# A change to a kernel

A Trainium2 kernel in raw Bass. Each change is traced through the code before it is run; then its result is given, and at the end why.

## The inputs

From the reference program:

~~~python
D_MODEL = 1024
BATCH = 1
SEQ = 1024
DEPTH = 1
D_MIX = D_MODEL
C_CONV = D_MIX // 4
C_POOL = D_MIX // 4
C_ATTN = D_MIX - C_CONV - C_POOL
DIFF_HEADS = 4
DIFF_HEAD_DIM = C_ATTN // (2 * DIFF_HEADS)
CONV_WIDTH = 31
POOL_WINDOWS = (2, 4, 8, 16)
POOL_GROUP = C_POOL // len(POOL_WINDOWS)
N_IN = 2 * C_CONV + C_POOL + 3 * C_ATTN
N_EXPERT_GROUPS = 4
EXPERTS_PER_GROUP = 4
N_EXPERTS = N_EXPERT_GROUPS * EXPERTS_PER_GROUP
D_EXPERT = D_MODEL // 4
MOE_TOP_K = 2
ATTN_BLOCK = 128
NORM_EPS = 1e-6
DEPTH_2 = 2
PLE_DIM = 256
EPS = 1e-6
MLA_HEADS = 4
MLA_Q_RANK = 384
MLA_KV_RANK = 256
MLA_NOPE = 128
MLA_ROPE = 64
MLA_V = 128
MLA_WIDTH = MLA_HEADS * MLA_V
ROPE_THETA = 10000.0
Q_BLOCK = 128
GLA_HEADS = 4
GLA_DK = 64
GLA_DV = 128
GLA_WIDTH = GLA_HEADS * GLA_DV
GLA_GATE_RANK = 16
GLA_TAU = 16.0
GLA_CHUNK = 64
D_MIX_2 = MLA_WIDTH + GLA_WIDTH
D_IN = sum(IN_SPLITS)
_drawn_inputs = setup_inputs
def setup_inputs(seed=0):
    out = dict(first_inputs(seed))
    for name, value in second_inputs(seed + 1).items():
        if name != "x":
            out[name + "_2"] = value
    return out
def setup_inputs(seed=0):
    import zlib
    import numpy as np
    out = dict(_drawn_inputs(seed))
    spreads = {}
    factors = {'conv_b': 3.333,
     'conv_ln_g': 4.686,
     'conv_ln_b': 5.549,
     'conv_pw_b': 3.004,
     'pool_scale': 4.021,
     'q_norm_g': 4.034,
     'k_norm_g': 3.552,
     'attn_sub_norm_g': 2.822,
     'router_g_b': 7.978,
     'router_e_b': 8.0,
     'ln_mix_2': 3.304,
     'mla_q_norm_2': 8.0,
     'mla_kv_norm_2': 8.0,
     'gla_b_gate_fwd_2': 4.463,
     'gla_b_gate_bwd_2': 4.271,
     'gla_out_norm_2': 6.697,
     'ple_norm_2': 8.0,
     'final_norm_2': 2.791}
    for name, (base, spread) in spreads.items():
        noise = np.random.default_rng([zlib.crc32(name.encode()), seed]).standard_normal(out[name].shape)
        drawn = base * np.exp(spread * noise) if base else spread * noise
        out[name] = __import__('jax').numpy.asarray(drawn.astype(out[name].dtype))
    for name, factor in factors.items():
        out[name] = (out[name] * factor).astype(out[name].dtype)
    return out
~~~

## The kernel

This version passes the check below. Parts that the changes do not touch are left out, as marked.

~~~python
from contextlib import ExitStack
import numpy as np
import concourse.bass as bass
from concourse import mybir
F32 = mybir.dt.float32
F32R = mybir.dt.float32r
I32 = mybir.dt.int32
U32 = mybir.dt.uint32
ALU = mybir.AluOpType
ACT = mybir.ActivationFunctionType
AX = mybir.AxisListType
ds = bass.ds
P = 128
S = 1024
D = 1024
NT = S // P
KD = D // P
HALF = 512
# ... lines 19 to 22 left out
DH = 64
# ... lines 24 to 31 left out
LAYERS = 2
C_CQ, C_CKV, C_KR, C_GA, C_GQ, C_GK, C_GV, C_LR, C_GG = 0, 384, 640, 704, 1216, 1472, 1728, 2240, 2272
CH = 64
NCH = S // CH
# ... lines 36 to 39 left out
L_MIX, L_PLE, L_QN, L_KVN, L_GB, L_GO = 0, 8, 16, 19, 21, 25
# ... lines 41 to 64 left out
def settle(eng, semaphore):
    eng.sem_inc(semaphore, 1)
def accumulate(pe, o, pairs):
    last = len(pairs) - 1
    for i, (l, r) in enumerate(pairs):
        mm = pe.matmul(o, l, r, start=(i == 0), stop=(i == last))
    return mm
def accumulate_split(pe, o, parts, before=None):
    last = len(parts) - 1
    for i, (lh, ll, rh, rl) in enumerate(parts):
        if before is not None:
            before(i)
        pe.matmul(o, lh, rh, start=(i == 0), stop=False)
        pe.matmul(o, lh, rl, start=False, stop=False)
        mm = pe.matmul(o, ll, rh, start=False, stop=(i == last))
    return mm
def program(nc, A, out, UPTO=99, dbg=None):
    ctx = ExitStack()
    with ctx:
        def sb(name, shape, dt=F32):
            return ctx.enter_context(nc.sbuf_tensor(name, shape, dt))
        def sem(name):
            return ctx.enter_context(nc.semaphore(name))
        def sems(name, n):
            return [sem(f"{name}{i}") for i in range(n)]
        big = -(-nc.sbuf_base // 32) * 32
        H = sb("H", [P, NT, D])
        HT = sb("HT", [P, KD, S])
        MIX = sb("MIX", [P, KD, S])
# ... lines 94 to 99 stand in the diff
        WTr = nc.alloc_sbuf_tensor_at("WT_lo", [P, 2, KD, HALF], F32R, offset=big + 3 * row + 4 * 4 * KD * P)
        X_at = big + 3 * row + 4 * 4 * KD * P + 4 * 2 * KD * HALF
        WF_at, WT_at = big + 3 * row, big + 3 * row + 4 * 4 * KD * P
        WFr = nc.alloc_sbuf_tensor_at("WF_lo", [P, 4, KD, P], F32R, offset=WF_at)
        wb_hi = nc.alloc_sbuf_tensor_at("WB_hi", [P, 3, KD, P], F32R, offset=X_at)
# ... lines 105 to 111 stand in the diff
        ident = sb("ident", [P, P])
        ones = sb("ones", [P, P])
        vec1 = sb("vec1", [P, NV1])
        vec2 = sb("vec2", [P, LAYERS + 1, NV2])
        vl = sb("vl", [P, NV2])
        kc = sb("kc", [P, NK])
        eps = sb("eps", [P, 1])
        mhalf = sb("mhalf", [P, 8])
# ... lines 120 to 131 stand in the diff
            return ps[:, b, at:at + n]
# ... lines 133 to 138 stand in the diff
        HTf = HT[:, :, :].rearrange("p k t -> p (k t)")
        MXf = MIX[:, :, :].rearrange("p k t -> p (k t)")
        WTf = WT[:, :, :, :].rearrange("p s k n -> p (s k n)")
        WFf = WF[:, :, :, :].rearrange("p s k n -> p (s k n)")
        def slot(flat, i, n=1):
            return flat[:, i * S:(i + n) * S]
        u_pad = Hf[:, 0:2108].rearrange("p (c t) -> p c t", c=2)
        y_cv = Hf[:, 2108:4156].rearrange("p (c t) -> p c t", c=2)
        sq_cv = Hf[:, 0:2048].rearrange("p (c t) -> p c t", c=2)
# ... lines 148 to 152 left out
        r_cv = MXf[:, 0:1024]
# ... lines 154 to 162 left out
        on = xn[:, 0, 0:384].rearrange("p (b q) -> p b q", b=3)
# ... lines 164 to 214 left out
        hg = MXf[:, 4096:6144].rearrange("p (b n) -> p b n", b=2)
        hgT = MXf[:, 6144:8192].rearrange("p (b k n) -> p b k n", b=2, k=KD)
# ... lines 217 to 240 stand in the diff
        rtmp = WFf[0:64, 1280:1792]
        p_tok = slot(WFf, 0, 2).rearrange("p (t c) -> p t c", t=NT)
        wpp = slot(WFf, 2, 2).rearrange("p (c n) -> p c n", c=2)
        pT = slot(X, 4, 2).rearrange("p (c t) -> p c t", c=2)
# ... lines 245 to 251 stand in the diff
        for pair in range(2):
            UNITS += [("gq", pair, C_GQ + pair * P, P), ("gk", pair, C_GK + pair * P, P)]
# ... lines 254 to 257 left out
        NU = len(UNITS)
        UI = {(k, i): u for u, (k, i, _, _) in enumerate(UNITS)}
        W_DMAS = [2 if k == "kl" else 1 for k, _, _, _ in UNITS]
        W_SOFAR = [sum(W_DMAS[v] for v in range(u % 2, u + 1, 2)) for u in range(NU)]
        W_LAYER = [sum(W_DMAS[s::2]) for s in range(2)]
        FILLS = [("p", 0, j) for j in range(8)]
# ... lines 264 to 274 left out
        n_tp, n_ht = sem("n_tp"), sem("n_ht")
        pool_chain, dve_chain, act_chain = sem("pool_chain"), sem("dve_chain"), sem("act_chain")
        b_w, b_ready, b_evac = sems("b_w", 3), sem("b_ready"), sems("b_evac", 2)
        p_ready = sem("p_ready")
        c_w, c_ready, c_evac = sems("c_w", 2), sem("c_ready"), sem("c_evac")
# ... lines 280 to 287 stand in the diff
            sem(n) for n in ("qz_ready", "s_ready", "s_max", "s_neg", "e_ready", "a_ready", "t_ready", "at_evac",
                             "o_ready", "o_cp", "o_n", "ot_ready", "ot_evac", "qz_zero"))
        wo_w, wo_ready, wo_evac = sems("wo_w", 2), sem("wo_ready"), sem("wo_evac")
        xn_st = sems("xn_st", 2)
# ... lines 292 to 297 left out
        m_tab, m_tok, m_dst = sem("m_tab"), sem("m_tok"), sem("m_dst")
        m_xt, m_ht, m_gu, m_sg, m_act, m_at, m_aT, m_dn, m_y = (
            sem(n) for n in ("m_xt", "m_ht", "m_gu", "m_sg", "m_act", "m_at", "m_aT", "m_dn", "m_y"))
        h_in = sem("h_in")
        comb = sem("comb")
# ... lines 303 to 308 stand in the diff
        for h in range(4):
# ... lines 310 to 317 left out
        l_ms, l_r, l_c = sem("l_ms"), sem("l_r"), sem("l_c")
        wh_ready, wl_ready, mx_hi, mx_lo = sem("wh_ready"), sem("wl_ready"), sem("mx_hi"), sem("mx_lo")
        uw, f_ready, f_evac = sems("uw", 2), sem("f_ready"), sems("f_evac", 2)
# ... lines 321 to 327 stand in the diff
            if t < NT:
                act.wait_ge(*ready(t))
                if squares is None:
                    act.wait_ge(n_tp, N * NT + (t + 1))
# ... lines 332 to 340 left out
        def nt_pool(pool, chain, N, scale=False):
# ... lines 342 to 350 left out
        def nt_pe(pe, N, t):
            pe.wait_ge(n_xn, N * NT + (t + 1))
            pe.wait_ge(n_ht, N * NT + (t + 1))
            for c in range(KD):
                tp = pe.transpose(bank(2 + 2 * (t % 2) + c // 4, P, (c % 4) * P), xn[:, t % 2, c * P:(c + 1) * P], ident[:, :])
            tp.then_inc(n_tp, 1)
        def nt_dve(dve, N, t, gain, to=HT):
            dve.wait_ge(n_tp, N * NT + (t + 3))
            for c in range(2):
                g = gain[:, 4 * c:4 * c + 4].unsqueeze(2).to_broadcast([P, 4, P])
                o = dve.tensor_tensor(to[:, 4 * c:4 * c + 4, t * P:(t + 1) * P], quads(2 + 2 * (t % 2) + c), g, ALU.mult)
            o.then_inc(n_ht, 1)
        def ht_ready(N, tiles=NT):
            return N * NT + (2 + tiles)
# ... lines 365 to 426 left out
        def layers(eng, layer):
            if UPTO < 90:
                layer(0)
            else:
                with eng.Fori(0, LAYERS) as L:
# ... lines 432 to 437 stand in the diff
            eng.drain().then_inc(dbgsem, 1)
        def locals_():
# ... lines 440 to 442 left out
        def _(sp):
# ... lines 444 to 543 left out
            def layer(L):
# ... lines 545 to 552 left out
                for u, (kind, i, c0, n) in enumerate(UNITS):
                    if u >= 2:
# ... lines 555 to 560 stand in the diff
                        up_weights(0)
                    if kind == "kl":
                        for to, c, m in ((0, C_KR, 64), (64, C_LR, 32)):
                            sp.dma_start(WF[:, 1 - u % 2, :, to:to + m], win[:, :, c:c + m]).then_inc(u_w[u % 2], 16)
# ... lines 565 to 577 stand in the diff
                    sp.wait_ge(f_ready, L * NF + FI[("p", h - 2, 7)] + 1)
                    up_weights(h)
                sp.wait_ge(f_ready, L * NF + FI[("v", 6, 0)] + 1)
                sp.dma_start(WT[:, 1, :, :], A["w_out_2"][ds(L, 1), :, HALF:D].rearrange("a (k p) c -> p (a k) c", p=P)).then_inc(wo_w[1], 16)
# ... lines 582 to 604 left out
        def _(pool):
# ... lines 606 to 626 left out
            for c in range(2):
# ... lines 628 to 635 left out
                for lo, ww in ((0, wA), (64, wB)):
# ... lines 637 to 641 left out
                    last = pool.tensor_tensor(pp[r, 2 * PADP:W0], ww[r, 2 * PADP:W0], pp[r, 2 * PADP:W0], ALU.subtract)
# ... lines 643 to 736 left out
            def layer(L):
# ... lines 738 to 754 stand in the diff
                pool.memset(HT[64:P, 5, :], 0.0).then_inc(hz_ready, 1)
# ... lines 756 to 764 left out
        def _(act):
# ... lines 766 to 812 left out
            for c in range(2):
                for half in range(2):
                    n = 2 * c + half
# ... lines 816 to 834 stand in the diff
                act.activation(MIX[:, m, half * HALF:(half + 1) * HALF], bank(n), ACT.Identity, bias=vec1[:, V_PB + m:V_PB + m + 1]).then_inc(pw_evac, 1)
# ... lines 836 to 896 left out
            def expert_act(i, o):
# ... lines 898 to 907 left out
                if has(i, o - 1):
                    act.wait_ge(m_dn, t)
                    wait_past(act, m_sc[p], i * 16 + 16 * ((o - 1) // 2))
                    act.activation(yb[:, p, :], psf[:, 6 * HALF:8 * HALF], ACT.Copy).then_inc(m_y, 1)
# ... lines 912 to 914 left out
            for half in range(2):
# ... lines 916 to 926 stand in the diff
                        hs = slice(half * HALF, (half + 1) * HALF)
                        act.wait_ge(u_ready, L * 2 * NU + 2 * u + half + 1)
# ... lines 929 to 946 left out
                        if kind in ("cq", "ckv"):
                            if (kind, i) == ("cq", 0):
                                act.wait_ge(*gla(L, "q", 3))
                            if (kind, i) == ("ckv", 0):
                                act.wait_ge(hz_ready, L * 2 + 1)
                            if (kind, i) == ("ckv", 1):
                                act.wait_ge(*gla(L, "done", 3))
                            to, sq = (c_q, sq_q) if kind == "cq" else (c_kv, sq_kv)
# ... lines 955 to 960 stand in the diff
                        act.wait_ge(*gla(L, "k", h - 1))
                    for half in range(2):
                        hs, bias = slice(half * HALF, (half + 1) * HALF), vl[:, L_GB + h:L_GB + h + 1]
# ... lines 964 to 968 left out
                def exps(h):
# ... lines 970 to 974 left out
                    act.activation(la, la, ACT.Exp, scale=1 / 16.0)
                    act.activation(cum, cum, ACT.Exp, scale=1 / 16.0)
# ... lines 977 to 990 stand in the diff
                    if h >= 1:
# ... lines 992 to 1051 left out
                for g in range(STEPS):
# ... lines 1053 to 1063 left out
                    if 1 <= g <= 4 * NT:
                        q = g - 1
                        G = q // 4
# ... lines 1067 to 1103 left out
                for u in range(2 * NT):
# ... lines 1105 to 1107 left out
                    if 2 <= u < 6:
                        weights_hi(3, 2 * (u - 2))
# ... lines 1110 to 1115 stand in the diff
            if UPTO < 90:
                return finish_debug(act)
        @block.tensor
        def _(pe):
# ... lines 1120 to 1159 left out
            for c in range(2):
                for half in range(2):
# ... lines 1162 to 1176 stand in the diff
            pe.wait_ge(pw_evac, 4)
            for g in range(NB + 5):
# ... lines 1179 to 1294 left out
            for t in range(NT - 1):
                nt_pe(pe, 2, t)
            def layer(L):
# ... lines 1298 to 1320 stand in the diff
                        pe.wait_ge(*gla(L, "kvc", h - 1))
                    for half in range(2):
                        mm = pe.matmul(bank(2 + half), wgs[:, h, :], lrz[:, half * HALF:(half + 1) * HALF], start=True, stop=True)
                    mm.then_inc(g_pe, 1)
                def inner(h):
# ... lines 1326 to 1335 stand in the diff
                    for t in range(NT):
                        tp = pe.transpose(bank(6 + t // 4, P, (t % 4) * P), la[:, t * P:(t + 1) * P], ident[:, :])
                    tp.then_inc(g_pe, 1)
# ... lines 1339 to 1349 stand in the diff
                    for t in range(NT):
                        ts = slice(t * P, (t + 1) * P)
                        mm = accumulate(pe, bank(6 + t // 4, P, (t % 4) * P), [(gv[h % 2][:, ts], Af[:, ts]), (gv[h % 2][:, ts], Ab[:, ts]),
# ... lines 1353 to 1391 left out
                def fill(f):
# ... lines 1393 to 1408 left out
                    else:
                        G = h
# ... lines 1411 to 1457 left out
                for n in range(2):
                    pe.wait_ge(wl_ready, L * 4 * KD + W_1 + (n + 1) * KD)
                    for t in range(NT):
# ... lines 1461 to 1467 stand in the diff
                        if u >= NT + 2 and UPTO > 13:
                            nt_pe(pe, L * 2 + 3, t - 2)
                    if n == 0:
                        pe.wait_ge(p_in, L * 32 + 32)
                        for b in range(4):
                            for t in range(4):
                                tp = pe.transpose(bank(2 + b, P, t * P), p_tok[:, 4 * (b % 2) + t, (b // 2) * P:(b // 2 + 1) * P], ident[:, :])
# ... lines 1475 to 1479 left out
                for n in range(2):
                    pe.wait_ge(wl_ready, L * 4 * KD + W_1 + (n + 3) * KD)
                    for t in range(NT):
# ... lines 1483 to 1489 stand in the diff
                        accumulate(pe, bank(6 + u % 2), [(pT[:, c, t * P:(t + 1) * P], wpp[:, c, n * HALF:(n + 1) * HALF]) for c in range(2)]).then_inc(pg_ready, 1)
# ... lines 1491 to 1498 left out
        def _(dve):
# ... lines 1500 to 1550 left out
            for n in range(2 * NT + 2):
# ... lines 1552 to 1570 left out
                if n >= 2:
# ... lines 1572 to 1574 left out
                    dve.tensor_scalar(to[:, :, (q % NT) * P:(q % NT + 1) * P], quads(2 + q % 2), vec1[:, gc:gc + 1], None, ALU.mult).then_inc(c_tev, 1)
            convolve(TAPS)
# ... lines 1577 to 1593 stand in the diff
            dve.wait_ge(idready, 4)
# ... lines 1595 to 1757 left out
            for t in range(NT):
                dve.wait_ge(x_in[t], 64)
                dve.tensor_tensor(H[:, t, :], H[:, t, :], y_tok[0][t], ALU.add).then_inc(comb, 1)
# ... lines 1761 to 1769 stand in the diff
            dve.wait_ge(iotas, 3)
# ... lines 1771 to 1774 left out
            def layer(L):
                hc = Chain(dve, dve_chain, L * (PER or 0) + base)
# ... lines 1777 to 1783 stand in the diff
                def gate(h):
# ... lines 1785 to 1793 left out
                    dve.tensor_tensor(chunks(gt), cc, refs.unsqueeze(2).to_broadcast([P, NCH, CH]), ALU.subtract)
# ... lines 1795 to 1806 stand in the diff
                    for par, to in ((0, q_even), (1, q_odd)):
                        v = lambda a: a.rearrange("p (t c i) -> p t c i", t=NT, c=2)[:, :, par, :]
                        o = dve.tensor_tensor(v(to), v(cum), v(q), ALU.mult)
# ... lines 1810 to 1815 stand in the diff
                            o = dve.copy_predicated(to[:, b * HALF:(b + 1) * HALF].rearrange("p (t i) -> p t i", t=4),
                                                    mask.bitcast(U32).unsqueeze(1).to_broadcast([P, 4, P]), quads(2 + 2 * d + b))
# ... lines 1818 to 1830 left out
                def finish(h):
# ... lines 1832 to 1834 left out
                    for half in range(2):
                        hs = slice(half * HALF, (half + 1) * HALF)
                        o = dve.tensor_tensor(sqg[:, hs], bank(6 + half), sqg[:, hs], ALU.mult)
                    hc.link(o)
                    dve.scalar_tensor_tensor(out=MIX[:, 4 + h, :], in0=sqg, scalar=vl[:, L_GO:L_GO + 1], in1=MIX[:, 4 + h, :], op0=ALU.mult, op1=ALU.mult).then_inc(g_dve, 1)
                def rotate(to, src, hs, tmp):
                    dve.tensor_tensor(tmp, src[64:P, :], rope[64:P, hs], ALU.mult)
                    hc.link(dve.tensor_tensor(to[0:64, hs], src[0:64, :], rope[0:64, hs], ALU.mult))
# ... lines 1843 to 1849 stand in the diff
                    causal(h)
                    scan_states(h)
# ... lines 1852 to 1862 left out
                def fill(f):
# ... lines 1864 to 1873 left out
                    else:
                        mm = MIX[:, h // 2, (h % 2) * HALF:(h % 2 + 1) * HALF]
                        o = dve.tensor_tensor(mm, bank(f % 2), mm, ALU.mult)
                    o.then_inc(f_evac[f % 2], 1)
                def weights_lo(i, k):
                    n = i % 2
# ... lines 1880 to 1886 stand in the diff
                    fill(f)
                f = 8
                for g in range(STEPS):
# ... lines 1890 to 1904 left out
                    if 1 <= g <= 4 * NT:
                        q = g - 1
                        G = q // 4
# ... lines 1908 to 1910 left out
                        dve.tensor_copy(PT[G % 2][:, 0:4, (q % 4) * P:(q % 4 + 1) * P], quads(6)).then_inc(a_tev[0], 1)
                    if g >= STEPS - KD:
                        weights_lo(0, g - (STEPS - KD))
                if UPTO <= 12:
# ... lines 1915 to 1920 stand in the diff
                        mix_lo(0, u + 2)
# ... lines 1922 to 1940 left out
                for u in range(2 * NT):
# ... lines 1942 to 1947 left out
                    if n == 1:
                        o.then_inc(h_in, 1)
                    if 2 <= u < 6:
# ... lines 1951 to 1965 stand in the diff
def kernel(**inputs):
# ... lines 1967 to 1977 left out
~~~

## The check

Each version is built for the chip and then run in the instruction-level simulator with its race detector on. The run must end, and the outputs must be finite and agree with the reference within bounds. A version can fail by a data race, a semaphore race, a deadlock, NaN or inf, wrong values, a read of memory that it has not written, or a refusal by the build. The simulator fills memory that was never written with NaN and refuses most reads of bytes that still belong to an earlier tile.

## Change 1, to the kernel above

~~~diff
--- before.py
+++ after.py
@@ -94,6 +94,8 @@
         WF = sb("WF", [P, 4, KD, P])
         WT = sb("WT", [P, 2, KD, HALF])
         X = sb("X", [P, 10240])
+        xn = sb("xn", [P, 2, D])
+        assert nc.sbuf_base == big + 4 * (3 * KD * S + 4 * KD * P + 2 * KD * HALF + 10240 + 2 * D)
         row = 4 * KD * S
         HTr = nc.alloc_sbuf_tensor_at("HT_hi", [P, KD, S], F32R, offset=big + row)
         MIXr = nc.alloc_sbuf_tensor_at("MIX_lo", [P, KD, S], F32R, offset=big + 2 * row)
@@ -105,7 +107,8 @@
         wc_hi = [nc.alloc_sbuf_tensor_at("WQ_hi", [P, KD, HALF], F32R, offset=X_at + 4 * 4 * S),
                  nc.alloc_sbuf_tensor_at("WK_hi", [P, KD, HALF], F32R, offset=WF_at), WTr[:, 1, :, :]]
         w_hi = [nc.alloc_sbuf_tensor_at(f"W_hi{i}", [P, KD, HALF], F32R, offset=X_at + 4 * KD * P * i) for i in (0, 6)]
-        assert nc.sbuf_base == X_at + 4 * 10240
+        wu_hi = nc.alloc_sbuf_tensor_at("WU_hi", [P, 2, KD, P], F32R, offset=X_at + 4 * 9 * S)
+        Hr = nc.alloc_sbuf_tensor_at("H_lo", [P, NT, KD, P], F32R, offset=big)
         w1_hi = [nc.alloc_sbuf_tensor_at("W1a_hi", [P, KD, HALF], F32R, offset=X_at), None]
         w1_hi[1] = (nc.alloc_sbuf_tensor_at("W1b_hi", [P, 6, HALF], F32R, offset=WF_at + 4 * KD * P),
                     nc.alloc_sbuf_tensor_at("W1c_hi", [P, 2, HALF], F32R, offset=X_at + 4 * 5 * S))
@@ -120,12 +123,13 @@
         ss = sb("ss", [P, 8])
         rs = sb("rs", [P, 8])
         stat = sb("stat", [P, 64])
-        xn = sb("xn", [P, 2, D])
         rope_w = sb("rope", [P, S + PADP])
         rope = rope_w[:, 0:S]
         shared = sb("shared", [P, 1280])
-        lamt = sb("lamt", [P, 4, DH])
-        pwb = sb("pwb", [P, 2, P])
+        small = sb("small", [P, 512])
+        lamt = small[:, 0:4 * DH].rearrange("p (i d) -> p i d", i=4)
+        pwb = small[:, 256:512].rearrange("p (c n) -> p c n", c=2)
+        marks = sb("marks", [P, 48])
         ps = ctx.enter_context(nc.psum_tensor("ps", [P, 8, HALF], F32))
         psf = ps[:, :, :].rearrange("p b n -> p (b n)")
         def bank(b, n=HALF, at=0):
@@ -133,6 +137,7 @@
         def quads(b):
             return ps[:, b, :].rearrange("p (c n) -> p c n", n=P)
         xn_dram = nc.dram_tensor("xn_dram", (S, D), F32).ap()
+        h_dram = nc.dram_tensor("h_dram", (S, D), F32).ap()
         y_dram = nc.dram_tensor("y_dram", (2 * S, D), F32).ap()
         slot_dram = nc.dram_tensor("slot_dram", (MTILES * P, 4), I32).ap()
         Hf = H[:, :, :].rearrange("p t d -> p (t d)")
@@ -217,24 +222,24 @@
         q_dup = [slot(X, 0), slot(X, 1)]
         k_dup = [slot(X, 2), slot(X, 3)]
         cum, la, gt, q_in, sqg = (slot(X, i) for i in range(4, 9))
-        wgs = X[:, 9 * S:9 * S + 4 * P].rearrange("p (h n) -> p h n", h=4)
-        refs, lasts, decay = (X[:, 9 * S + 512 + 16 * i:9 * S + 528 + 16 * i] for i in range(3))
-        k_in = MIX[:, 1, :]
+        wgs = small[:, :].rearrange("p (h n) -> p h n", h=4)
+        refs, lasts, decay = (marks[:, 16 * i:16 * i + 16] for i in range(3))
+        kf, kb = slot(WTf, 0), slot(WTf, 1)
         q_even, q_odd = slot(WTf, 2), slot(WTf, 3)
         kv = slot(WTf, 4, 2).rearrange("p (c v) -> p c v", c=NCH)
         st = slot(WTf, 6, 2).rearrange("p (c v) -> p c v", c=NCH)
-        ks, Af, Ab = (MIX[:, i, :] for i in (0, 2, 3))
+        ks_even, ks_odd, Af, Ab = (MIX[:, i, :] for i in range(4))
         gv = [slot(WFf, 2), slot(WFf, 3)]
-        lrz = xn[:, 0, :]
+        lrz = xn[:, 1, :]
         reset = shared[:, 0:S]
         mask_f, mask_b = shared[:, S:S + P], shared[:, S + P:S + 2 * P]
-        y_tok = [[slot(MXf, t) for t in range(NT)], [slot(WTf, t) for t in range(NT)]]
+        y_tok = [[slot(X, t) for t in range(NT)], [slot(WTf, t) for t in range(NT)]]
         c_q = [slot(X, i) for i in range(3)]
         c_kv = [slot(X, 3), slot(X, 4)]
         kr = slot(X, 5)
-        sq_q = [slot(X, 6), slot(X, 7), xn[:, 0, :]]
+        sq_q = [slot(X, 6), slot(X, 7), slot(WTf, 0)]
         sq_kv = [xn[:, 1, :], slot(X, 8)]
-        r_q, r_kv = slot(X, 9), slot(X, 6)
+        r_q, r_kv = slot(WTf, 4), slot(X, 6)
         PT = [WTf[:, 4 * S:8 * S].rearrange("p (k q) -> p k q", k=KD), X[:, 6 * S:10 * S].rearrange("p (k q) -> p k q", k=KD)]
         uq = [WFf[:, o:o + 768].rearrange("p (k n) -> p k n", k=3) for o in (2048, 0)]
         ukv = [WFf[:, o + 768:o + 1280].rearrange("p (k n) -> p k n", k=2) for o in (2048, 0)]
@@ -245,7 +250,7 @@
         sgp = slot(WFf, 0).rearrange("p (b n) -> p b n", b=2)
         fgain = rope[:, :]
         krr = slot(X, 8)
-        kr0 = xn[0:64, 1, :]
+        kr0 = xn[64:P, 1, :]
         pos_i = X[:, 7 * S:8 * S].bitcast(I32)
         ang, turns = slot(X, 8), slot(X, 9)
         UNITS = [("kl", 0, C_KR, 96)]
@@ -280,8 +285,8 @@
         c_red, c_rs, c_qn, c_tp, c_tev = (sem(n) for n in ("c_red", "c_rs", "c_qn", "c_tp", "c_tev"))
         cv_dve, pool_d = sem("cv_dve"), sem("pool_d")
         pl_ready, pl_evac = sem("pl_ready"), sem("pl_evac")
-        ln_mu, ln_xc, ln_sq, ln_var, ln_sd, ln_n, ln_ys, pw_ready, pw_evac = (
-            sem(n) for n in ("ln_mu", "ln_xc", "ln_sq", "ln_var", "ln_sd", "ln_n", "ln_ys", "pw_ready", "pw_evac"))
+        ln_pe, ln_dve, ln_act = sem("ln_pe"), sem("ln_dve"), sem("ln_act")
+        pw_ready, pw_evac = sem("pw_ready"), sem("pw_evac")
         lam_e, padded = sem("lam_e"), sem("padded")
         pw_in = sem("pw_in")
         qz_ready, s_ready, s_max, s_neg, e_ready, a_ready, t_ready, at_evac, o_ready, o_cp, o_n, ot_ready, ot_evac, qz_zero = (
@@ -303,6 +308,9 @@
         v2_in, vl_ready, row_in, rope_set = (
             sem(n) for n in ("v2_in", "vl_ready", "row_in", "rope_set"))
         z_ready, lz_ready, hz_ready, wg_in, kr_done = (sem(n) for n in ("z_ready", "lz_ready", "hz_ready", "wg_in", "kr_done"))
+        uh_ready, ul_ready = sem("uh_ready"), sem("ul_ready")
+        v_tp, v_ev = sem("v_tp"), sem("v_ev")
+        h_st, h_back = sems("h_st", 2), sem("h_back")
         u_w, u_ready, u_evac = sems("u_w", 2), sem("u_ready"), sems("u_evac", 2)
         g_pe, g_act, g_dve = sem("g_pe"), sem("g_act"), sem("g_dve")
         GLA_STEPS = {g_pe: [("z", 0)], g_act: [("t", 0), ("e", 0)], g_dve: [("d", 0), ("k", 0), ("q", 0)]}
@@ -321,7 +329,6 @@
         a_s, a_neg, a_e, a_p, a_t, a_tev = sem("a_s"), sem("a_neg"), sem("a_e"), sem("a_p"), sems("a_t", 2), sems("a_tev", 2)
         p_in, p_tp, p_ev, pg_ready, pg_sg, pg_evac = sem("p_in"), sem("p_tp"), sem("p_ev"), sem("pg_ready"), sem("pg_sg"), sem("pg_evac")
         f_out, out_st = sem("f_out"), sem("out_st")
-        dbgsem, dbgdma = sem("dbgsem"), sem("dbgdma")
         settled = sem("settled")
         block = ctx.enter_context(nc.Block())
         def nt_act(act, N, t, ready, stored=None, squares=None, scale=True):
@@ -432,6 +439,8 @@
                     layer(L)
         def unit_evac(L, u, half):
             return L * NU + (u + 2)
+        def mx_at(L, j, t):
+            return L * 3 * NT + (2 * NT + j * NT + t + 1)
         def fill_evac(L, f):
             return L * (NF // 2) + (f // 2 + 2)
         def finish_debug(eng):
@@ -555,6 +564,10 @@
                         sp.wait_ge(u_ready, L * 2 * NU + 2 * (u - 1))
                         settle(sp, settled)
                     if u == 1:
+                        for t in range(NT):
+                            sp.wait_ge(h_in, L * NT + (t + 1))
+                            settle(sp, settled)
+                            sp.dma_start(h_dram[t * P:(t + 1) * P, :], H[:, t, :]).then_inc(h_st[2 * t // NT], 16)
                         sp.wait_ge(h_in, L * NT + NT)
                         settle(sp, settled)
                     if (kind, i) == ("ga", 0):
@@ -565,13 +578,18 @@
                     else:
                         sp.dma_start(WF[:, 1 - u % 2, :, 0:n], win[:, :, c0:c0 + n]).then_inc(u_w[u % 2], 16)
                     if u == 1:
-                        sp.wait_ge(z_ready, L + 1)
+                        sp.wait_ge(z_ready, L * 2 + 1)
                         for r, name in ((0, "gla_w_gate_fwd_2"), (1, "gla_w_gate_bwd_2")):
                             sp.dma_start(wgs[16 * r:16 * r + 16, :, 64 * r:64 * r + 64],
                                          A[name][ds(L, 1)].rearrange("a r (h d) -> r (a h) d", h=4)).then_inc(wg_in, 16)
                 sp.dma_start(WT[:, 0, :, :], A["w_out_2"][ds(L, 1), :, 0:HALF].rearrange("a (k p) c -> p (a k) c", p=P)).then_inc(wo_w[0], 16)
                 sp.wait_ge(u_ready, L * 2 * NU + 2 * NU)
                 up_weights(1)
+                for half in range(2):
+                    sp.wait_ge(h_st[half], L * 64 + 64)
+                settle(sp, settled)
+                for t in range(NT):
+                    sp.dma_start(H[:, t, :], h_dram[t * P:(t + 1) * P, :]).then_inc(h_back, 16)
                 if UPTO <= 11:
                     return
                 for h in (2, 3):
@@ -738,17 +756,30 @@
                 hc = Chain(pool, pool_chain, L * 2 * NT + base)
                 pool.wait_ge(h_in, L * NT + NT)
                 pool.tensor_copy(vl[:, :], vec2[:, ds(L, 1), :].rearrange("p a n -> p (a n)")).then_inc(vl_ready, 1)
+                def unit_lo(u):
+                    w, n = 1 - u % 2, UNITS[u][3]
+                    pool.wait_ge(uh_ready, L * NU + (u + 1))
+                    settle(pool, settled)
+                    pool.tensor_tensor(WFr[:, w, :, 0:n], WF[:, w, :, 0:n], wu_hi[:, w, :, 0:n].bitcast(F32), ALU.subtract).then_inc(ul_ready, 1)
+                unit_lo(0)
                 pool.memset(wgs, 0.0)
-                pool.memset(WT[:, 0, :, :], 0.0)
-                pool.memset(MIX[:, 0:4, :], 0.0).then_inc(z_ready, 1)
+                pool.memset(WT[:, 0, :, :], 0.0).then_inc(z_ready, 1)
                 pool.wait_ge(n_tp, L * 2 * NT + (3 * NT + 2))
                 settle(pool, settled)
-                pool.memset(lrz, 0.0).then_inc(lz_ready, 1)
+                pool.memset(lrz[0:64, :], 0.0).then_inc(lz_ready, 1)
+                unit_lo(1)
+                pool.wait_ge(mx_lo, mx_at(L, 0, NT - 1))
+                settle(pool, settled)
+                pool.memset(MIX[:, 0:4, :], 0.0).then_inc(z_ready, 1)
+                for u in range(2, 16):
+                    unit_lo(u)
                 pool.wait_ge(kr_done, L + 1)
                 pool.wait_ge(*gla(L, "kt", 3))
                 settle(pool, settled)
                 pool.memset(kr[64:P, :], 0.0)
                 pool.tensor_copy(kr[0:64, :], kr0).then_inc(hz_ready, 1)
+                for u in range(16, NU):
+                    unit_lo(u)
                 pool.wait_ge(u_ready, L * 2 * NU + 2 * NU)
                 settle(pool, settled)
                 pool.memset(HT[64:P, 1, :], 0.0)
@@ -816,19 +847,19 @@
                     act.wait_ge(pl_ready, n + 1)
                     act.activation(MIX[:, 2 + c, half * HALF:(half + 1) * HALF], bank(n), ACT.Copy, scale=vec1[:, V_PS + c:V_PS + c + 1]).then_inc(pl_evac, 1)
             for half in range(2):
-                act.wait_ge(ln_xc, half + 1)
+                act.wait_ge(ln_dve, half + 1)
                 for c in range(2):
                     sq = act.activation(sq_cv[:, c, half * HALF:(half + 1) * HALF], y_cv[:, c, half * HALF:(half + 1) * HALF], ACT.Square)
-                sq.then_inc(ln_sq, 1)
+                sq.then_inc(ln_act, 1)
             for half in range(2):
-                act.wait_ge(ln_var, half + 1)
-                act.activation(r_cv[:, half * HALF:(half + 1) * HALF], bank(6 + half), ACT.Sqrt, scale=1.0 / 256, bias=eps[:, 0:1]).then_inc(ln_sd, 1)
+                act.wait_ge(ln_pe, half + 3)
+                act.activation(r_cv[:, half * HALF:(half + 1) * HALF], bank(6 + half), ACT.Sqrt, scale=1.0 / 256, bias=eps[:, 0:1]).then_inc(ln_act, 1)
             for half in range(2):
-                act.wait_ge(ln_n, half + 1)
+                act.wait_ge(ln_dve, half + 3)
                 for c in range(2):
                     yy = y_cv[:, c, half * HALF:(half + 1) * HALF]
                     si = act.activation(yy, yy, ACT.Silu, scale=vec1[:, V_LG + c:V_LG + c + 1], bias=vec1[:, V_LB + c:V_LB + c + 1])
-                si.then_inc(ln_ys, 1)
+                si.then_inc(ln_act, 1)
             for n in range(4):
                 half, m = n // 2, n % 2
                 act.wait_ge(pw_ready, n + 1)
@@ -916,11 +947,27 @@
                 act.sem_inc(u_evac[half], 1)
                 act.sem_inc(f_evac[half], 1)
             PER = 4 * 2 + 4 + 2
+            def rows_hi(act, L, t):
+                act.wait_ge(n_ht, ht_ready(L * 2 + 2, t + 1))
+                ts = slice(t * P, (t + 1) * P)
+                act.activation(HTr[:, :, ts], MIX[:, :, ts], ACT.Copy).then_inc(mx_hi, 1)
             for t in range(NT + 1):
                 nt_act(act, 2, t, lambda t: (h_in, t + 1), squares=psf[:, 6 * HALF:8 * HALF])
+                if 4 <= t < NT:
+                    rows_hi(act, 0, t - 4)
             def layer(L):
                 hc = Chain(act, act_chain, L * PER)
+                def unit_hi(u):
+                    w, n = 1 - u % 2, UNITS[u][3]
+                    act.wait_ge(u_w[u % 2], L * 16 * W_LAYER[u % 2] + 16 * W_SOFAR[u])
+                    act.activation(wu_hi[:, w, :, 0:n], WF[:, w, :, 0:n], ACT.Copy).then_inc(uh_ready, 1)
                 act.wait_ge(vl_ready, L + 1)
+                act.wait_ge(n_tp, L * 2 * NT + (3 * NT + 1))
+                unit_hi(0)
+                for t in range(4, NT - 1):
+                    rows_hi(act, L, t)
+                unit_hi(1)
+                rows_hi(act, L, NT - 1)
                 def evac(kind, i):
                     u = UI[(kind, i)]
                     for half in range(2):
@@ -955,6 +1002,12 @@
                             act.activation(to[i][:, hs], bank(half), ACT.Copy)
                             o = act.activation(sq[i][:, hs], bank(half), ACT.Square)
                         o.then_inc(u_evac[half], 1)
+                        if 1 <= u < NU - 1 and half == 0:
+                            unit_hi(u + 1)
+                    if kind == "gv":
+                        for half in range(2):
+                            act.wait_ge(v_tp, L * 8 + (2 * i + half + 1))
+                            act.activation(gv[i % 2][:, half * HALF:(half + 1) * HALF], bank(half), ACT.Copy).then_inc(v_ev, 1)
                 def gate(h):
                     act.wait_ge(*gla(L, "z", h))
                     if h >= 1:
@@ -977,14 +1030,15 @@
                     act.activation(decay, lasts, ACT.Exp, scale=1 / 16.0).then_inc(g_act, 1)
                 def ks_copy(h):
                     act.wait_ge(*gla(L, "kt", h))
-                    act.wait_ge(z_ready, L + 1)
+                    act.wait_ge(z_ready, L * 2 + 2)
                     for half in range(2):
-                        o = act.activation(ks[:, half * HALF:(half + 1) * HALF], bank(6 + half), ACT.Copy)
+                        act.activation(ks_even[0:64, half * HALF:(half + 1) * HALF], ps[0:64, 6 + half, :], ACT.Copy)
+                        o = act.activation(ks_odd[64:P, half * HALF:(half + 1) * HALF], ps[64:P, 6 + half, :], ACT.Copy)
                     o.then_inc(g_act, 1)
                 def kv_copy(h):
                     act.wait_ge(*gla(L, "kv", h))
                     for b in range(4):
-                        o = act.activation(kv[:, 8 * (b % 2):8 * (b % 2) + 8, :].rearrange("p (c two) v -> p two c v", two=2)[:, b // 2, :, :], quads(2 + b), ACT.Copy)
+                        o = act.activation(kv[:, 4 * b:4 * b + 4, :], quads(2 + b), ACT.Copy)
                     o.then_inc(g_act, 1)
                 def square(h):
                     act.wait_ge(*gla(L, "o", h))
@@ -1110,6 +1164,8 @@
                         weights_hi(3, 2 * (u - 2) + 1)
                     if u >= NT + 1:
                         nt_act(act, L * 2 + 4, u - NT - 1, lambda t: (h_in, L * NT + (NT + t + 1)))
+                    if u >= NT + 4:
+                        rows_hi(act, L + 1, u - NT - 4)
                 for t in (NT - 1, NT):
                     nt_act(act, L * 2 + 4, t, lambda t: (h_in, L * NT + (NT + t + 1)))
             layers(act, layer)
@@ -1162,15 +1218,15 @@
                     pe.matmul(bank(2 * c + half), pwb[:, c, :], p_pad[:, c, PADP + half * HALF:PADP + (half + 1) * HALF], start=True, stop=True).then_inc(pl_ready, 1)
             pe.wait_ge(cv_dve, 1)
             for half in range(2):
-                accumulate(pe, bank(4 + half), [(ones[:, :], y_cv[:, c, half * HALF:(half + 1) * HALF]) for c in range(2)]).then_inc(ln_mu, 1)
+                accumulate(pe, bank(4 + half), [(ones[:, :], y_cv[:, c, half * HALF:(half + 1) * HALF]) for c in range(2)]).then_inc(ln_pe, 1)
             for half in range(2):
-                pe.wait_ge(ln_sq, half + 1)
-                accumulate(pe, bank(6 + half), [(ones[:, :], sq_cv[:, c, half * HALF:(half + 1) * HALF]) for c in range(2)]).then_inc(ln_var, 1)
+                pe.wait_ge(ln_act, half + 1)
+                accumulate(pe, bank(6 + half), [(ones[:, :], sq_cv[:, c, half * HALF:(half + 1) * HALF]) for c in range(2)]).then_inc(ln_pe, 1)
             pe.wait_ge(pl_evac, 4)
             pe.wait_ge(pw_in, 80)
             for n in range(4):
                 half, m = n // 2, n % 2
-                pe.wait_ge(ln_ys, half + 1)
+                pe.wait_ge(ln_act, half + 5)
                 accumulate(pe, bank(n), [(cpw[:, c, m * P:(m + 1) * P], y_cv[:, c, half * HALF:(half + 1) * HALF]) for c in range(2)]).then_inc(pw_ready, 1)
             if UPTO <= 4:
                 return finish_debug(pe)
@@ -1298,23 +1354,32 @@
                 def unit(kind, i):
                     u = UI[(kind, i)]
                     s = u % 2
-                    pe.wait_ge(u_w[s], L * 16 * W_LAYER[s] + 16 * W_SOFAR[u])
+                    w = 1 - s
+                    if u == 0:
+                        nt_pe(pe, L * 2 + 2, NT - 1)
+                    pe.wait_ge(ul_ready, L * NU + (u + 1))
                     for half in range(2):
-                        if u == 0 and half == 1:
-                            nt_pe(pe, L * 2 + 2, NT - 1)
                         if u == 0:
-                            pe.wait_ge(n_ht, ht_ready(L * 2 + 2, (half + 1) * NT // 2))
+                            pe.wait_ge(mx_lo, mx_at(L, 0, (half + 1) * NT // 2 - 1))
                         pe.wait_ge(u_evac[half], L * NU + u + 1)
-                        if kind == "gv":
+                        if u >= 1 and UNITS[u - 1][0] == "gv":
+                            pe.wait_ge(v_ev, L * 8 + (2 * UNITS[u - 1][1] + half + 1))
+                        m, hs = UNITS[u][3], slice(half * HALF, (half + 1) * HALF)
+                        mm = accumulate_split(pe, ps[0:m, half, :].rearrange("p (t n) -> p t n", t=4),
+                                                  [(wu_hi[:, w, k, 0:m], WFr[:, w, k, 0:m], HTr[:, k, hs].rearrange("p (t n) -> p t n", t=4), Hr[:, 4 * half:4 * half + 4, k, :])
+                                                   for k in range(KD)])
+                        mm.then_inc(u_ready, 1)
+                    if kind == "gv":
+                        for half in range(2):
+                            pe.wait_ge(u_evac[half], unit_evac(L, u, half))
                             for t in range(4):
-                                mm = accumulate(pe, bank(half, P, t * P), [(HT[:, k, (4 * half + t) * P:(4 * half + t + 1) * P], WF[:, 1 - s, k, :]) for k in range(KD)])
-                        else:
-                            m = UNITS[u][3]
-                            mm = accumulate(pe, ps[0:m, half, :], [(WF[:, 1 - s, k, 0:m], HT[:, k, half * HALF:(half + 1) * HALF]) for k in range(KD)])
-                        mm.then_inc(u_ready, 1)
+                                at = (4 * half + t) * P
+                                tp = pe.transpose(bank(half, P, t * P), gv[i % 2][:, at:at + P], ident[:, :])
+                            tp.then_inc(v_tp, 1)
                 def gates(h):
                     if h == 0:
                         pe.wait_ge(wg_in, L * 32 + 32)
+                        pe.wait_ge(kr_done, L + 1)
                         for half in range(2):
                             pe.wait_ge(u_evac[half], unit_evac(L, 0, half))
                     else:
@@ -1326,10 +1391,9 @@
                     pe.wait_ge(*gla(L, "k", h))
                     if h >= 1:
                         pe.wait_ge(*gla(L, "r", h - 1))
-                    for d in range(2):
+                    for d, kk in enumerate((kf, kb)):
                         for t in range(NT):
-                            r = slice(64 * d, 64 * d + 64)
-                            mm = pe.matmul(bank(2 + 2 * d + t // 4, P, (t % 4) * P), k_in[r, t * P:(t + 1) * P], q_in[r, t * P:(t + 1) * P], start=True, stop=True)
+                            mm = pe.matmul(bank(2 + 2 * d + t // 4, P, (t % 4) * P), kk[:, t * P:(t + 1) * P], q_in[:, t * P:(t + 1) * P], start=True, stop=True)
                     mm.then_inc(g_pe, 1)
                     if h >= 1:
                         pe.wait_ge(*gla(L, "done", h - 1))
@@ -1339,11 +1403,10 @@
                 def states(h):
                     pe.wait_ge(*gla(L, "ks", h))
                     pe.wait_ge(*gla(L, "am", h))
-                    for half in range(2):
-                        pe.wait_ge(u_evac[half], unit_evac(L, UI[("gv", h)], half))
-                    for c in [*range(0, NCH, 2), *range(1, NCH, 2)]:
-                        r, ts = slice(CH * (c % 2), CH * (c % 2) + CH), slice(c // 2 * P, (c // 2 + 1) * P)
-                        mm = pe.matmul(bank(2 + 2 * (c % 2) + c // 8, P, (c // 2 % 4) * P), ks[r, ts], gv[h % 2][r, ts], start=True, stop=True)
+                    pe.wait_ge(v_ev, L * 8 + 2 * h + 2)
+                    for c in range(NCH):
+                        t = c // 2
+                        mm = pe.matmul(bank(2 + c // 4, P, (c % 4) * P), (ks_even, ks_odd)[c % 2][:, t * P:(t + 1) * P], gv[h % 2][:, t * P:(t + 1) * P], start=True, stop=True)
                     mm.then_inc(g_pe, 1)
                 def outputs(h):
                     pe.wait_ge(*gla(L, "st", h))
@@ -1461,7 +1524,7 @@
                         u, ts = n * NT + t, slice(t * P, (t + 1) * P)
                         pe.wait_ge(wo_evac, L * 2 * NT + (2 * NT + u - 1))
                         if n == 0:
-                            pe.wait_ge(mx_lo, L * 2 * NT + 2 * NT + (t + 1))
+                            pe.wait_ge(mx_lo, mx_at(L, 1, t))
                         accumulate_split(pe, bank(u % 2), [(HTr[:, k, ts], MIXr[:, k, ts], w_hi[n][:, k, :], WTr[:, n, k, :]) for k in range(KD)]).then_inc(wo_ready, 1)
                         if u == NT + 2 and UPTO > 13:
                             pe.wait_ge(p_ev, L * 4 + 4)
@@ -1483,7 +1546,7 @@
                         u, ts = n * NT + t, slice(t * P, (t + 1) * P)
                         pe.wait_ge(pg_evac, L * 2 * NT + u + 1)
                         if n == 0:
-                            pe.wait_ge(mx_lo, L * 2 * NT + 2 * NT + (NT + t + 1))
+                            pe.wait_ge(mx_lo, mx_at(L, 2, t))
                         accumulate_split(pe, bank(u % 2), [(HTr[:, k, ts], MIXr[:, k, ts], w_hi[n][:, k, :], WTr[:, n, k, :]) for k in range(KD)])
                         if u == 0:
                             nt_pe(pe, L * 2 + 3, NT - 1)
@@ -1577,17 +1640,17 @@
             dve.drain().then_inc(cv_dve, 1)
             for half in range(2):
                 hs = slice(half * HALF, (half + 1) * HALF)
-                dve.wait_ge(ln_mu, half + 1)
+                dve.wait_ge(ln_pe, half + 1)
                 for c in range(2):
                     xc = dve.scalar_tensor_tensor(out=y_cv[:, c, hs], in0=bank(4 + half), scalar=-1.0 / 256, in1=y_cv[:, c, hs], op0=ALU.mult, op1=ALU.add)
-                xc.then_inc(ln_xc, 1)
+                xc.then_inc(ln_dve, 1)
             for half in range(2):
                 hs = slice(half * HALF, (half + 1) * HALF)
-                dve.wait_ge(ln_sd, half + 1)
+                dve.wait_ge(ln_act, half + 3)
                 chain.link(dve.reciprocal(r_cv[:, hs], r_cv[:, hs]))
                 for c in range(2):
                     yn = dve.tensor_tensor(y_cv[:, c, hs], y_cv[:, c, hs], r_cv[:, hs], ALU.mult)
-                yn.then_inc(ln_n, 1)
+                yn.then_inc(ln_dve, 1)
             if UPTO <= 4:
                 return finish_debug(dve)
             dve.wait_ge(c_ready, 3 * NT)
@@ -1761,9 +1824,9 @@
                 dve.wait_ge(comb, t + 1)
                 dve.tensor_tensor(H[:, t, :], H[:, t, :], y_tok[1][t], ALU.add).then_inc(h_in, 1)
                 if UPTO > 10 and t >= 2:
-                    nt_dve(dve, 2, t - 2, vec2[:, 0, L_MIX:L_MIX + 8])
+                    nt_dve(dve, 2, t - 2, vec2[:, 0, L_MIX:L_MIX + 8], MIX)
             if UPTO > 10:
-                nt_dve(dve, 2, NT - 2, vec2[:, 0, L_MIX:L_MIX + 8])
+                nt_dve(dve, 2, NT - 2, vec2[:, 0, L_MIX:L_MIX + 8], MIX)
             if UPTO <= 10:
                 return finish_debug(dve)
             dve.sem_inc(pg_evac, 2)
@@ -1777,7 +1840,17 @@
                 next_gain = vec2[:, ds(L + 1, 1), L_MIX:L_MIX + 8].rearrange("p a n -> p (a n)")
                 dve.wait_ge(vl_ready, L + 1)
                 settle(dve, settled)
-                nt_dve(dve, L * 2 + 2, NT - 1, vl[:, L_MIX:L_MIX + 8])
+                def rows_lo(t):
+                    if t % 4 == 0:
+                        dve.wait_ge(h_st[t // 4], L * 64 + 64)
+                    dve.wait_ge(mx_hi, mx_at(L, 0, t))
+                    ts = slice(t * P, (t + 1) * P)
+                    dve.tensor_tensor(Hr[:, t, :, :], MIX[:, :, ts], HTr[:, :, ts].bitcast(F32), ALU.subtract).then_inc(mx_lo, 1)
+                for t in range(4):
+                    rows_lo(t)
+                nt_dve(dve, L * 2 + 2, NT - 1, vl[:, L_MIX:L_MIX + 8], MIX)
+                for t in range(4, NT):
+                    rows_lo(t)
                 dirs = ((slice(0, 64), 1), (slice(64, P), -1))
                 def chunks(a):
                     return a.rearrange("p (c i) -> p c i", c=NCH)
@@ -1795,12 +1868,13 @@
                     dve.tensor_tensor(chunks(la), lasts.unsqueeze(2).to_broadcast([P, NCH, CH]), cc, ALU.subtract).then_inc(g_dve, 1)
                 def products(h):
                     dve.wait_ge(*gla(L, "e", h))
-                    dve.wait_ge(z_ready, L + 1)
+                    dve.wait_ge(z_ready, L * 2 + 1)
                     for half in range(2):
                         dve.wait_ge(u_evac[half], unit_evac(L, UI[("gk", h // 2)], half))
                     q, k = q_dup[h % 2], k_dup[h % 2]
                     dve.tensor_tensor(q_in, q_in, q, ALU.mult)
-                    dve.tensor_tensor(k_in, gt, k, ALU.mult)
+                    dve.tensor_tensor(kf[0:64, :], gt[0:64, :], k[0:64, :], ALU.mult)
+                    dve.tensor_tensor(kb[64:P, :], gt[64:P, :], k[64:P, :], ALU.mult)
                     dve.tensor_tensor(la, la, k, ALU.mult).then_inc(g_dve, 1)
                     if h >= 1:
                         dve.wait_ge(*gla(L, "o", h - 1))
@@ -1810,6 +1884,7 @@
                     o.then_inc(g_dve, 1)
                 def causal(h):
                     dve.wait_ge(*gla(L, "a", h))
+                    dve.wait_ge(z_ready, L * 2 + 2)
                     settle(dve, settled)
                     for d, (to, mask) in enumerate(((Af, mask_f), (Ab, mask_b))):
                         for b in range(2):
@@ -1843,7 +1918,7 @@
                     return dve.tensor_tensor(to[0:64, hs], to[0:64, hs], tmp, ALU.add)
                 for half in range(2):
                     dve.wait_ge(u_evac[half], unit_evac(L, 0, half))
-                rotate(kr0, krr, slice(0, S), q_in[0:64, :]).then_inc(kr_done, 1)
+                rotate(kr0, krr, slice(0, S), q_in[64:P, :]).then_inc(kr_done, 1)
                 gate(0)
                 products(0)
                 for h in range(4):
@@ -1880,7 +1955,7 @@
                     dve.wait_ge(wh_ready, L * 4 * KD + W_1 + (i * KD + k + 1))
                     dve.tensor_tensor(WTr[:, n, k, :], WT[:, n, k, :], w_hi[n][:, k, :].bitcast(F32), ALU.subtract).then_inc(wl_ready, 1)
                 def mix_lo(j, t):
-                    dve.wait_ge(mx_hi, L * 2 * NT + 2 * NT + (j * NT + t + 1))
+                    dve.wait_ge(mx_hi, mx_at(L, 1 + j, t))
                     ts = slice(t * P, (t + 1) * P)
                     dve.tensor_tensor(MIXr[:, :, ts], MIX[:, :, ts], HTr[:, :, ts].bitcast(F32), ALU.subtract).then_inc(mx_lo, 1)
                 for f in range(8):
@@ -1915,6 +1990,7 @@
                     return
                 for t in range(2):
                     mix_lo(0, t)
+                dve.wait_ge(h_back, L * 128 + 128)
                 for u in range(2 * NT):
                     n, t = u // NT, u % NT
                     if u + 2 < NT:
@@ -1951,15 +2027,16 @@
                         weights_lo(3, 2 * (u - 2))
                         weights_lo(3, 2 * (u - 2) + 1)
                     if u >= NT + 3:
-                        nt_dve(dve, L * 2 + 4, u - NT - 3, next_gain)
+                        nt_dve(dve, L * 2 + 4, u - NT - 3, next_gain, MIX)
                 for t in (NT - 3, NT - 2):
-                    nt_dve(dve, L * 2 + 4, t, next_gain)
+                    nt_dve(dve, L * 2 + 4, t, next_gain, MIX)
                 assert PER is None or hc.n == PER, (hc.n, PER)
             layers(dve, layer)
             if UPTO < 90:
                 return finish_debug(dve)
             dve.wait_ge(row_in, 32)
             dve.wait_ge(n_ht, ht_ready(2 * LAYERS + 2, NT - 1))
+            dve.wait_ge(mx_hi, mx_at(LAYERS, 0, 3))
             for t in range(NT):
                 dve.wait_ge(n_rs, (2 * LAYERS + 2) * NT + t + 1)
                 dve.scalar_tensor_tensor(out=HT[:, t, :], in0=H[:, t, :], scalar=rs[:, t:t + 1], in1=fgain, op0=ALU.mult, op1=ALU.mult).then_inc(f_out, 1)
~~~

### Trace

1. The hunks, in order.
- `xn` moves directly behind `X`; a new assert on `sbuf_base`.
- New F32R aliases: `wu_hi` at `X_at + 4*9*S`, `Hr` over `H`.
- `lamt`, `pwb` become views of `small`; `marks` is new; `h_dram` is new.
- `wgs` moves to `small`, `refs/lasts/decay` to `marks`; `kf, kb` in `WT` slots 0, 1; `ks_even, ks_odd, Af, Ab` in `MIX` 0..3; `lrz` to `xn[:, 1]`; `y_tok[0]` to `X`; `sq_q[2]`, `r_q` to `WT`.
- `kr0` moves from `xn[0:64, 1]` to `xn[64:P, 1]`.
- Seven `ln_*` semaphores merge into `ln_pe`, `ln_dve`, `ln_act`; new `uh_ready`, `ul_ready`, `v_tp`, `v_ev`, `h_st`, `h_back`; `dbgsem`, `dbgdma` go.
- `mx_at` counts three groups per layer.
- SP: `H` is stored to `h_dram` and loaded back; `z_ready` counts two per layer.
- Pool: `unit_lo`, split memsets, `lrz[0:64]` only.
- ACT: `ln_*` renames, `rows_hi`, `unit_hi`, `gv` evacuation, `ks_copy`, `kv_copy`.
- PE: `ln_*` renames, `unit` by `accumulate_split` in banks 0, 1, `gv` transposes, full-height `inner` and `states` matmuls, `mx_at` waits.
- DVE: `nt_dve` writes `MIX`, `rows_lo`, `kf`/`kb`, `rotate` with `q_in[64:P]`, waits on `h_back` and `mx_hi`.

2. Does the layout assert hold? `H`, `HT`, `MIX` are 8192 words each (3·KD·S = 24576), `WF` 4096, `WT` 8192, `X` 10240, `xn` 2048. These are the terms of the assert, all multiples of 32 bytes. Growth is `marks`, 192 bytes; `small` (512 words) equals `lamt` plus `pwb`. `wu_hi` holds 2·8·128 = 2048 words from `X` word 9216: `wu_hi[:, 0]` is `X` slot 9, `wu_hi[:, 1]` is `xn[:, 0]`. `xn[:, 1]` stays clear of it, which is where `lrz` and `kr0` now sit.

3. Merged `ln_*` counts. `ln_pe`: means give 1, 2, variances 3, 4; DVE waits 1, 2, ACT waits 3, 4. `ln_act`: squares 1, 2, roots 3, 4, Silu 5, 6; PE waits 1, 2 and 5, 6, DVE 3, 4. `ln_dve`: 1, 2 then 3, 4; ACT waits the same values. Each semaphore has one incrementing engine, so each value names one instruction.

4. `mx_at`. For L = 0, j = 0 it gives 17..24, j = 1 gives 25..32, j = 2 gives 33..40; L = 1 starts at 41. The base of 16 is the old `2 * NT`. ACT increments `mx_hi` for t = 0..3 in the prologue (`4 <= t < NT`), t = 4..6 and 7 inside the layer: 8. At the layer's end u = 12..15 gives `rows_hi(act, L + 1, 0..3)`. For L = 1 these are 65..68, and the final wait `mx_at(2, 0, 3)` = 48 + 16 + 4 = 68 agrees.

5. Can `rows_hi` block? `rows_hi(0, 0)` waits `n_ht` ≥ 16 + 3 = 19, given by `nt_dve(2, 0)` at loop trip t = 2, which needs `nt_pe(2, 0)` and, on ACT, earlier `nt_act` trips only. In the layer ACT waits `n_tp` ≥ 25, the value after PE's seven prologue tiles (18 + 7). `rows_hi(L, 7)` needs `nt_dve(…, 7)`, which needs `nt_pe(…, 7)`, now the first thing in `unit` for u = 0, ahead of `pe.wait_ge(ul_ready, …)`. DVE's `rows_lo(0..3)` need `h_st[0]` = 64, four stores of 16 after `h_in` 1..4. The chain has no cycle in the printed lines.

6. `wu_hi[:, 1]` over `xn[:, 0]`. `unit_hi(0)` has w = 1. Tile 6 is the last reader of `xn[:, 0]` (`t % 2 = 0`), and `act.wait_ge(n_tp, … 3 * NT + 1)` = 25 is its transpose. Tile 7 uses `xn[:, 1]`; the `lrz` memset waits `n_tp` ≥ 26. Both are closed by those waits.

7. `H` round trip. `rows_lo(0)` and `rows_lo(4)` wait `h_st[0]`, `h_st[1]` at the full 64 before `Hr` is written. The reload follows `sp.wait_ge(u_ready, … 2 * NU)`, after PE's last read of `Hr`. DVE waits `h_back` = 128 = 8·16 before its output loop. The lines where other engines read `H` later are left out.

8. The rotary key. `rotate` is unchanged and is now called with `to = kr0 = xn[64:P, 1, :]`, `src = krr = slot(X, 8)`, `tmp = q_in[64:P, :]`. Start partitions per instruction:
- `dve.tensor_tensor(tmp, src[64:P, :], rope[64:P, hs], ALU.mult)`: inputs at 64 and 64.
- `dve.tensor_tensor(to[0:64, hs], src[0:64, :], rope[0:64, hs], ALU.mult)`: `to[0:64]` indexes the view, so the output is partitions 64..127; inputs at 0 and 0.
- `dve.tensor_tensor(to[0:64, hs], to[0:64, hs], tmp, ALU.add)`: inputs at 64 and 64.
Is an instruction refused for unequal starts? The Trainium skill, "VectorE: DVE Perf Modes", states that the back end compares the start partitions of the SBUF inputs of `tensor_tensor` and refuses a difference; the inputs match in all three, because `tmp` moved together with `kr0`. The values are the same sum, 64 partitions higher, and `pool.tensor_copy(kr[0:64, :], kr0)` brings them down.

9. That Pool copy now reads partitions 64..127 and writes 0..63. The Trainium skill, "GPSIMD Engine Reference", states that each core works on its own 16 partitions for ordinary compute; whether a shifted copy is refused, the Trainium skill does not say. Its neighbour `pool.memset(kr[64:P, :], 0.0)` writes other partitions. This stays an open risk of refusal.

10. Does `lrz` collide with `kr0`? Both are `xn[:, 1]`. Pool zeroes rows 0..63, ACT's write of the low-rank rows is left out, DVE writes rows 64..127. The gate matmul reads all 128 rows, and `pe.wait_ge(kr_done, L + 1)` in `gates(0)` orders it behind `rotate`. `wgs` rows 32..127 are zero from `pool.memset(wgs, 0.0)`, so the finite key values add nothing. Is `rotate` ordered behind PE's read of tile 7? DVE's `nt_dve(…, 7)` waits `n_tp` ≥ 26 earlier. `sq_kv[0]` overwrites `xn[:, 1]` after `act.wait_ge(hz_ready, L * 2 + 1)`, the Pool copy's increment.

11. `MIX` zeroing. `pool.memset(MIX[:, 0:4, :], 0.0)` waits `mx_lo` ≥ 24, the last `rows_lo` read, each of which followed its `rows_hi`. `ks_copy` and `causal` wait `z_ready` ≥ 2L + 2; `products` waits 2L + 1 for `kf`, `kb`. The unused halves stay zero, so full-height matmuls select the same rows as before; `kv[:, 4b:4b+4]` matches bank `2 + c // 4`.

12. Weight slots. `unit_hi(u + 1)` follows the evacuation of unit u, half 0, whose `u_ready` value 2u + 1 covers unit u − 1, the last reader of that `wu_hi` slot. Counts: u = 0, 1, then 2..NU − 1. `unit_lo` subtracts in place after `uh_ready`. For `gv`, PE transposes wait `u_evac`, ACT's copy back waits `v_tp`, and the next unit waits `v_ev` before reusing bank `half`; four heads give 8 per layer.

13. `sq_q[2]` overwrites `kf` after `gla "q" 3`; `kf`'s last reader is `inner(3)`, and whether that wait covers it depends on `GLA_STEPS` lines and ACT's order, which are left out. The same holds for `r_q` over `kv`, and for the writer of `y_tok[0]` in `X`.

14. Weighing. No printed line gives a certain fault. The riskiest new access is the gate matmul reading `lrz` rows 64..127, written by `rotate` as `kr0`; `pe.wait_ge(kr_done, L + 1)` closes it. Possible but unshown: a race on the moved `WT` views, a refusal of the shifted Pool copy, too many semaphores. The forecast is a pass.

Verdict before the run: it passes the check (chance of passing: 57 in 100).

### Result

The version failed with a data race.

~~~text
RaceCondition: Serialization hazard (Pool instruction with Q7 core 4 writing SBUF partitions 64-79 then Pool instruction with Q7 core 0 writing SBUF partitions 64-79): the earlier instruction is Pool instruction #406 and engine Pool is only synchronized with Pool instructions through #405 when the current instruction issues; two Q7 cores both reading, or both writing, the same 16 SBUF partitions at the same time can corrupt data and hang the Pool engine (seen on trn2 hardware). Make the Pool engine wait for the earlier instruction's completion before it issues the current one.
Earlier instruction:
I-1823 :  PL TensorTensor out=[dt.float32r@WF_lo_52_set:[[4096, 128], [1, 1024]]] in=[dt.float32@WF_set:[[4096, 128], [1, 1024]], dt.float32@WU_hi_58_set:[[2048, 128], [1, 1024]]] op=AluOpType.subtract  update:S[ul_ready]++1
Current instruction:
I-1833 :  PL Memset out=[dt.float32@X_set+660480:[[10240, 64], [1, 1024]]] mode=Const constant=0 
~~~

## Trying a fix

The message pairs Pool #406, a subtract from `WF` and `WU_hi` into `WF_lo` over 128 partitions, with a later memset. The memset's offset 660480 is 64 · 10240 + 5 · 1024: `X` slot 5 from partition 64, so `kr[64:P, :]`. The subtract is `unit_lo(15)`, in half w = 0. Cores count from the operand's start partition, so core 4 writes 64-79 in the subtract and core 0 in the memset. The change put `for u in range(2, 16)` right before the memset, and neither `kr_done` nor `gla(L, "kt", 3)` covers unit 15. A repair can make Pool wait for `ul_ready` = L · NU + 16. The same slip stands behind the pair: `unit_lo(16)` uses core 4 on 64-79 after the memset and the copy from `kr0` used core 0, so it must wait for `hz_ready`. After the last unit, `u_ready` already covers the `HT[64:P]` memsets.

~~~diff
--- before.py
+++ after.py
@@ -776,7 +776,9 @@
                 pool.wait_ge(kr_done, L + 1)
                 pool.wait_ge(*gla(L, "kt", 3))
+                pool.wait_ge(ul_ready, L * NU + 16)
                 settle(pool, settled)
                 pool.memset(kr[64:P, :], 0.0)
                 pool.tensor_copy(kr[0:64, :], kr0).then_inc(hz_ready, 1)
+                pool.wait_ge(hz_ready, L * 2 + 1)
                 for u in range(16, NU):
                     unit_lo(u)
~~~

Sixteen units have raised `ul_ready` by L · NU + 16, so the first wait names `unit_lo(15)`; `hz_ready` is 2L + 1 at the copy, and each core finishes the memset before it. Both waits are for instructions Pool has already issued, so they add no cycle, and Pool alone is seen to raise both counts. The pair also keeps the copy's reads of partitions 64-127 apart from both units. What remains is a second fault that the first hid, in the moved views or the left-out lines. Chance of passing: 66 in 100.

The patched version passed the check.

The run confirms the wait on `ul_ready`: Pool now waits for the subtract's completion, a real cure. Neither wait was run alone, and the patched version was not run on a chip. That `unit_lo(16)` "must wait for `hz_ready`" is unproven: its `uh_ready` wait may already cover the copy through ACT, depending on left-out lines. The cost is overlap between neighbouring Pool instructions; nothing of the change is undone.

## Why change 1 failed

The rule comes from the message: two Q7 cores must not both write, or both read, the same 16 partitions at once, even at different bytes. In the earlier kernel no `unit_lo` stood there, and the waits before the memset likely covered the preceding Pool work through other engines. On trn2 such a meeting has been seen to corrupt data and hang the engine; whether the cores meet depends on timing.

The trace in hindsight. Step 9 reached the memset but compared it only with the copy after it: "Its neighbour `pool.memset(kr[64:P, :], 0.0)` writes other partitions." The instruction before it, the last `unit_lo` of `range(2, 16)`, was never visited; step 12 says only "`unit_lo` subtracts in place after `uh_ready`".

Two things were assumed: that Pool instructions on different bytes need no ordering, and that "each core works on its own 16 partitions". Taken as a fixed map, the latter is false, since the cores are counted from the operand's start partition. Step 9 cited the Trainium skill, "GPSIMD Engine Reference", without its warning that consecutive Pool instructions are no barrier between the cores.

The printed lines show no Pool wait on `ul_ready` before the memset. Whether `gla(L, "kt", 3)` covered the subtract through PE depended on lines left out, so it should have stood as an open race. Step 14 lists no race between Pool instructions among its possible faults and calls the gate matmul's read of `lrz` the riskiest new access.

The feared refusal of the shifted copy was unfounded, and so was the race feared on the moved `WT` views: the patched version keeps both and passes.

To carry over. When two Pool instructions whose operands start at different partitions (0 against 64) both write, or both read, the same 16 partitions through different cores, look for a wait of the later one that covers the earlier one's completion, even where the bytes differ and even where other Pool instructions stand between them.
